# A change to a kernel

A Trainium2 kernel in raw Bass. Each change is traced through the code before it is run; then its result is given, and at the end why.

## The inputs

From the reference program:

~~~python
D_MODEL = 1024
BATCH = 1
SEQ = 512
DEPTH = 1
D_PLE = 256
HEAD_DIM = 64
ROPE_DIM = HEAD_DIM // 4
ROPE_THETA = 500000.0
N_HEADS_A = 8
N_HEADS_B = 8
WIDTH_A = N_HEADS_A * HEAD_DIM
WIDTH_B = N_HEADS_B * HEAD_DIM
N_IDX_HEADS = 8
IDX_DIM = 64
TOPK_MAX = 256
Q_BLOCK = 128
EPS = 1e-6
NEG = -1e30
SPLITS = (WIDTH_A, HEAD_DIM, HEAD_DIM, WIDTH_A,
          N_IDX_HEADS * IDX_DIM, IDX_DIM, N_IDX_HEADS,
          WIDTH_B, WIDTH_B, WIDTH_B, N_HEADS_B, WIDTH_B)
D_IN = sum(SPLITS)
DEPTH_2 = 2
GRID_W = 64
CTX_LEN = 256
D_MIX = D_MODEL
BRANCH_W = D_MIX // 2
A_HEADS = 8
A_QK = BRANCH_W // (2 * A_HEADS)
A_V = 2 * A_QK
CONV_W = 3
C_HEADS = 8
C_HEAD_DIM = BRANCH_W // C_HEADS
NA_KH = 8
NA_KW = 16
D_GROUPS = 8
D_GROUP_W = BRANCH_W // D_GROUPS
ROPE_BASE = 10000.0
N_EVEN = (DEPTH_2 + 1) // 2
N_ODD = DEPTH_2 // 2
EVEN_IN = 8 * BRANCH_W
ODD_IN = 6 * BRANCH_W
_drawn_inputs = setup_inputs
def setup_inputs(seed=0):
    out = dict(first_inputs(seed))
    for name, value in second_inputs(seed + 1).items():
        if name != "x":
            out[name + "_2"] = value
    return out
def setup_inputs(seed=0):
    import zlib
    import numpy as np
    out = dict(_drawn_inputs(seed))
    spreads = {}
    factors = {'g_post': 13.034,
     'g_ple': 17.108,
     'lam_a_2': 64.0,
     'subln_a_2': 34.301,
     'rpb_c_2': 38.17,
     'b_mod_2': 7.485,
     'norm_pre_2': 2.787,
     'norm_post_2': 3.896}
    for name, (base, spread) in spreads.items():
        noise = np.random.default_rng([zlib.crc32(name.encode()), seed]).standard_normal(out[name].shape)
        drawn = base * np.exp(spread * noise) if base else spread * noise
        out[name] = __import__('jax').numpy.asarray(drawn.astype(out[name].dtype))
    for name, factor in factors.items():
        out[name] = (out[name] * factor).astype(out[name].dtype)
    return out
~~~

## The kernel

This version passes the check below. Parts that the changes do not touch are left out, as marked.

~~~python
from contextlib import ExitStack
import numpy as np
import concourse.bass as bass
from concourse import mybir
F32 = mybir.dt.float32
F32R = mybir.dt.float32r
ALU = mybir.AluOpType
ACT = mybir.ActivationFunctionType
AX = mybir.AxisListType
P = 128
S = 512
L = 256
D = 1024
NK = D // P
ST = S // P
# ... lines 16 to 40 left out
NEAR_FROM = (0, 64, 192, 256)
# ... lines 42 to 47 left out
UNITS = {}
_n = 0
for _name, _k in STREAM:
    UNITS[_name] = list(range(_n, _n + _k))
    _n += _k
N_UNITS = _n
GRANULES = []
# ... lines 55 to 62 left out
N_GRANULES = len(GRANULES)
# ... lines 64 to 106 left out
def lay_out(a):
# ... lines 108 to 111 left out
    part = {n: w[:, o[j]:o[j + 1]] for j, n in enumerate(
        ("qa", "ka", "va", "ga", "qi", "ki", "wi", "qb", "kb", "vb", "fb", "gb"))}
# ... lines 114 to 133 left out
    stream = np.zeros((4 * N_GRANULES, P, 512), f)
# ... lines 135 to 144 left out
        stream[places] = chunks[f"mod{l}_{i}"].reshape(NK, P, 512)
    stream = np.ascontiguousarray(
# ... lines 147 to 165 left out
    for t, first in enumerate(NEAR_FROM):
        q, key = place[P * t:P * t + P, None], place[None, first:first + WINDOW]
# ... lines 168 to 181 left out
class Attention:
# ... lines 183 to 188 left out
    def next_preps(self, i):
        length = 4 if self.maps == 2 else 2 * self.tiles
        group, at = divmod(i, length)
        at -= 1 if self.maps == 2 else 2
        return (group + 1, at) if at in (0, 1) and (group + 1) * length < self.steps else None
def build(nc, dram, out):
    with ExitStack() as ctx:
# ... lines 196 to 200 left out
        XH, XL = (sb(n, [P, NK, S], F32R) for n in ("x_high", "x_low"))
        CH, CL = (sb(n, [P, NK, L], F32R) for n in ("ctx_high", "ctx_low"))
# ... lines 203 to 205 left out
        BH, BL = (sb(n, [P, 4, S], F32R) for n in ("b_high", "b_low"))
        B_BOTH = nc.alloc_sbuf_tensor_at("b_both", [P, 8 * S], dtype=F32R, offset=nc.sbuf_base - 4 * 8 * S)
        KH, KL = (sb(n, [P, 4, S + L], F32R) for n in ("k_high", "k_low"))
        QM = sb("q_masked", [P, 4, 2, S], F32R)
        WH, WL = (sb(n, [P, ROOM, 512], F32R) for n in ("w_high", "w_low"))
        RAW = sb("w_raw", [P, 2, 4, 512])
# ... lines 212 to 229 left out
        CHA, CLA = (t[:, :, :].rearrange("p (a two) n -> p a (two n)", two=2) for t in (CH, CL))
# ... lines 231 to 244 left out
        bank_full = [sem(f"bank_full{b}") for b in range(8)]
        bank_free = [sem(f"bank_free{b}") for b in range(8)]
        raw_in = [sem(f"raw_in{s}") for s in range(2)]
        w_hi, w_lo, w_used = sem("w_hi"), sem("w_lo"), sem("w_used")
        named = {}
        def sig(name):
            if name not in named:
                named[name] = sem(name)
            return named[name]
        def tile_in(t):
            return sig(f"x_in{t}" if t < ST else f"ctx_in{t - ST}")
        before, begun, tile_norm = {}, {}, {}
# ... lines 257 to 277 left out
        PLACE, before_in_place = {}, {}
# ... lines 279 to 288 left out
        fills, count, turn = {}, [0] * 8, {}
        unit_done = {}
        fed, ended = {"i": [], "ab": [], "n": [], "e": []}, {}
        closed, closed_at = [], {}
        def filled(eng, key):
            b, n = fills[key]
            eng.wait_ge(bank_full[b], n + 1)
# ... lines 296 to 299 left out
        def frees(ins, key):
            ins.then_inc(bank_free[fills[key][0]], 1)
# ... lines 302 to 318 left out
        PREPS = {}
# ... lines 320 to 329 left out
        def place_before(name, p):
            p, first = p - 4, PREPS["n"] if name == "n" else 0
# ... lines 332 to 437 left out
        N_G = arena(10240, 4, S)
        N_ROW = GROW[:, :, :].rearrange("p a n -> p (a n)")
        N_BROW, N_NROW = (MA[:, 2 * n:2 * n + 2, :].rearrange("p a n -> p (a n)") for n in range(2))
        N_O = arena(8192, ST, D)
# ... lines 442 to 447 stand in the diff
        def _(pe):
            def open_bank(key, b):
                fills[key] = (b, count[b])
                if count[b]:
                    pe.wait_ge(bank_free[b], count[b])
                if b in tied:
                    pe.wait_ge(*tied.pop(b))
                count[b] += 1
                return BANK[b]
            def open_two(key, b):
                open_bank(key, b)
                if count[b + 1]:
                    pe.wait_ge(bank_free[b + 1], count[b + 1])
                tied[b + 1] = (bank_free[b], count[b])
                return PS[:, 512 * b:512 * b + 1024]
# ... lines 463 to 466 left out
            def next_bank(key):
                n = turn[pool[0]] = turn.get(pool[0], -1) + 1
                return open_bank(key, pool[0][n % len(pool[0])])
            def fills_bank(mm, key):
                mm.then_inc(bank_full[fills[key][0]], 1)
            used, tied, unit_read = [0], {}, set()
            by_k = lambda hi, lo, n: [(hi[:, k, :], lo[:, k, :]) for k in range(n)]
            X, C, B, CA = (by_k(*p) for p in ((XH, XL, NK), (CH, CL, NK), (BH, BL, 4), (CHA, CLA, 4)))
# ... lines 475 to 477 left out
            def tiles(chunk, k, x, c=None, part="xc"):
                units, spec = UNITS[chunk], SPEC[chunk]
                u = units[k]
                pe.wait_ge(w_hi, u + 1)
                pe.wait_ge(w_lo, u + 1)
                wh, wl = PLACE[u]
                mine = [i for i, s in enumerate(spec) if s[0][-1] in part or ("x" in part and s[0][-1] != "c")]
                gives_back = part == "xc" or u in unit_read
                unit_read.add(u)
                for i in mine:
# ... lines 488 to 490 left out
                    first, last = kk == 0, kk == len(units) * len(spec) // n_tiles - 1
                    acc = next_bank(key) if first else BANK[fills[key][0]]
                    hi, lo = (c if kind.endswith("c") else x)[kk]
                    if kind == "fc":
                        one, two = slice(a, a + P), slice(a + P, b)
                        for n, (w, r) in enumerate(((wh, hi), (wh, lo), (wl, hi))):
                            pe.matmul(acc[:, 0:L], w[:, one], r, start=(first and n == 0), stop=False)
                        passes = ((wh[:, two], hi), (wh[:, two], lo), (wl[:, two], hi))
# ... lines 499 to 502 left out
                    else:
                        rows = slice(P * j, P * j + P)
# ... lines 505 to 510 left out
                    if last:
                        fills_bank(mm, key)
                        bk, n = fills[key]
                        if i == mine[-1] and gives_back:
                            unit_done[u] = (bank_full[bk], n + 1)
                    elif i == mine[-1] and gives_back:
                        used[0] += 1
                        mm.then_inc(w_used, 1)
                        unit_done[u] = (w_used, used[0])
                    yield
            def slim(chunk):
                units = UNITS[chunk]
                for part, x in enumerate((X, C)):
                    key = (chunk, part)
                    acc = open_bank(key, 6 + part)
                    for k in range(NK):
                        u = units[k // 4]
                        pe.wait_ge(w_hi, u + 1)
                        pe.wait_ge(w_lo, u + 1)
                        w = slice(P * (k % 4), P * (k % 4) + P)
                        wh, wl = (t[:, w] for t in PLACE[u])
                        hi, lo = x[k]
                        o = acc[:, 0:hi.shape[-1]]
                        for n, (l, r) in enumerate(((wh, hi), (wh, lo), (wl, hi))):
                            mm = pe.matmul(o, l, r, start=k == 0 and n == 0, stop=k == NK - 1 and n == 2)
                        if k == NK - 1:
                            fills_bank(mm, key)
                            closed.append(key)
                            if part:
                                unit_done[u] = (bank_full[fills[key][0]], fills[key][1] + 1)
                        elif part and k == 3:
                            used[0] += 1
                            mm.then_inc(w_used, 1)
                            unit_done[u] = (w_used, used[0])
# ... lines 545 to 548 left out
            def stream(*chunks):
                for chunk in chunks:
                    for k in range(len(UNITS[chunk])):
                        yield from tiles(chunk, k, X)
            def feed(phase, pieces, n):
                before = set(unit_done)
                for _ in range(n):
                    next(pieces, None)
                new = set(unit_done) - before
                fed[phase].append(max(new) if new else (fed[phase] or [-1])[-1])
                for chunk, units in UNITS.items():
                    if units[-1] in new:
                        ended[chunk] = (phase, len(fed[phase]) - 1)
                while closed:
# ... lines 563 to 569 stand in the diff
                    mm = pe.matmul(acc[32 * j:32 * j + 32, :], MX[:, 4 * half + j, :], RAW[:, g % 2, j, :],
                                   start=half == 0, stop=half == 1)
                if half:
                    fills_bank(mm, key)
                else:
                    mm.then_inc(sig("mod_half"), 1)
            def modulate_whole(layer, i, bank):
                key = (f"mod{layer}_{i}", 0)
# ... lines 578 to 584 stand in the diff
                    if not half:
                        mm.then_inc(sig("mod_half"), 1)
                fills_bank(mm, key)
            def turn_row(layer, i, acc):
# ... lines 589 to 592 left out
                fills_bank(mm, ("modT", layer, i))
            def turn_due():
                while due:
                    layer, i = due.pop()
                    turn_row(layer, i, next_bank(("modT", layer, i)))
            def gemm(chunk, x, c=None, ready=None, midway=None, part="xc"):
                n = len(UNITS[chunk])
                for k in range(n):
# ... lines 601 to 604 left out
                        modulate(*GUEST[chunk], int(k > 1))
                    if k == min(3, n - 2):
                        turn_due()
                    if k == 5 and midway:
# ... lines 609 to 642 stand in the diff
                    for t in range(tiles):
                        mm = pe.transpose(acc[:, P * t:P * t + P], src[t][:, P * k:P * k + P], ident)
                    fills_bank(mm, (name, k))
            def turn_pairs(name, src, pairs=range(NK // 2)):
                for p in pairs:
                    acc = next_bank((name, p))
# ... lines 649 to 652 left out
                    fills_bank(mm, (name, p))
            def score_pair(keys, banks, prep, t, kh, kl, more=()):
                pe.wait_ge(sig("qm"), prep + 1)
                qh, ql = (q[:, P * t:P * t + P] for q in query_place(prep))
                accs = [open_bank(key, bank)[:, 0:kh.shape[-1]] for key, bank in zip(keys, banks)]
                passes = [(qh, kh), (ql, kh), (qh, kl)]
                for n, (q, k) in enumerate(passes):
                    for hh, acc in enumerate(accs):
                        rows = half_of(hh)
                        mm = pe.matmul(acc, q[rows, :], k[rows, :], start=n == 0, stop=not more and n == 2)
                        if not more and n == 2:
                            fills_bank(mm, keys[hh])
                qm_last[prep] = keys[-1]
                return accs
            pe.wait_ge(sig("ident_in"), 16)
            accs = [next_bank(("xT", k)) for k in range(NK)]
            for t in range(ST):
                pe.wait_ge(sig("xn"), t + 1)
                for k in range(NK):
                    mm = pe.transpose(accs[k][:, P * t:P * t + P], A_X[:, t, P * k:P * k + P], ident)
                    if t == ST - 1:
                        fills_bank(mm, ("xT", k))
            gemm("keys", X, ready=turned("xT"))
            gemm("qi", X)
            unit("qa", 0, X)
            unit("qa", 1, X)
# ... lines 679 to 681 left out
            acc = next_bank(("vw", 0))
            for t in range(ST):
                mm = pe.transpose(acc[:, P * t:P * t + P], A_KF[:, 1, P * t:P * t + P], ident)
            fills_bank(mm, ("vw", 0))
            pool[0] = ALL
            for k in range(2, NK):
                unit("qa", k, X)
            pe.wait_ge(sig("ki_split"), 2)
            pool[0] = UPPER
            pieces, n_pieces = stream("qb", "kb"), 2 * 4 * NK
            for first in range(0, len(INDEX), 4):
                for i in (first, first + 2):
# ... lines 694 to 707 left out
            def score_both(s):
# ... lines 709 to 721 left out
                accs = score_pair(keys, (s % 4, s % 4 + 1), prep_of(name, pr), t, kh, kl, more=name == "b")
                if name == "b":
                    for hh, acc in enumerate(accs):
                        rows, head = slice(64 * hh, 64 * hh + 40), 2 * pr + hh
                        pe.matmul(acc, HEAD_R[rows, head:head + 1].broadcast_to((40, P)), CT[rows, 0:w],
                                  start=False, stop=False)
                    for hh, acc in enumerate(accs):
                        fills_bank(pe.matmul(acc[:, P * t:w], IDENT_R, CAUSAL_R, start=False, stop=True), keys[hh])
            def turn_both(s):
# ... lines 731 to 733 left out
                acc = open_bank(key, 4 + i % 2)
                for kt in range(ATT[name].tile(i) + 1):
                    mm = pe.transpose(acc[:, P * kt:P * kt + P], A_P[:, i % 4, P * kt:P * kt + P], ident)
                fills_bank(mm, key)
            def values_both(n):
# ... lines 739 to 743 left out
                acc = open_bank(key, 5)
                for duo in (d - 1, d):
# ... lines 746 to 748 left out
                    own = slice(P * (duo % 2), P * (duo % 2) + P)
# ... lines 750 to 755 left out
                fills_bank(mm, key)
            pool[0] = LAST
            pieces = stream(*NARROW)
# ... lines 759 to 769 left out
            gemm("mb0", X)
            gemm("mb1", X)
# ... lines 772 to 774 left out
            def turn_input(k):
                if k == 3:
                    pe.wait_ge(sig("p_in"), 16 * ST)
                    turns("pT", ST, M_PIN, range(2))
# ... lines 779 to 785 stand in the diff
                def ready(k):
                    if k in (1, 2):
                        pool[0] = turning
                        turns(name, ST, src, range(2 * k + 2, 2 * k + 4))
                        pool[0] = summing
                    done(k)
# ... lines 792 to 796 left out
            gemm("pg0", X, ready=behind("x1T", rows_of(M_X), (4, 5), pool[0], turned("x1T")))
# ... lines 798 to 806 left out
            by_tiles("pg1", X, last_pair)
            def gate_rows(layer, parts=(4, 5)):
                for i in parts:
                    consumed(pe, (f"mod{layer}_{i}", 0))
                    for v in range(2 - layer):
                        key = ("modG", layer, i, v)
                        acc = next_bank(key)
                        fills_bank(pe.matmul(acc[:, :], SEL[:, 2 + P * v:2 + P * v + P], gate_row(layer, i),
                                             start=True, stop=True), key)
            pe.wait_ge(sig("cT_lo"), NK // 2)
            pool[0] = (5, 7)
            for k in range(NK):
                unit("e_q", k, X, C, "c")
            pool[0] = (4, 6)
            for k in range(4):
                unit("e_k", k, X, C, "c")
# ... lines 823 to 826 left out
            for k in range(4, NK):
                unit("e_k", k, X, C, "c")
            pool[0] = (5, 7, 1, 2)
            gemm("e_q", X, C, ready=behind("x2T", G_XN, (3, 0), pool[0], split("x2T_lo")), part="x")
            pool[0] = (3, 0, 4, 6)
            gemm("e_k", X, C, part="x")
            for k in range(NK):
                pool[0] = (5, 7, 1, 2, 4, 6)
                unit("e_v", k, X, C)
            pool[0] = ALL
            def score_even(s):
                x, pr, t, hh = EVEN[s]
                w, head, c = keys_of(s), 2 * pr + hh, P * t if x else S + P * t
                for kind in "kq":
# ... lines 841 to 847 stand in the diff
                        mm = pe.matmul(acc[:, c0:c1], q, k[:, c0:c1], start=True, stop=True)
                    fills_bank(mm, key)
            def turn_even(s, c):
                pe.wait_ge(sig("e_p"), s + 1)
                key = ("e", "T", s, c)
                acc = open_bank(key, 4)
                for kt in range(c, min(keys_of(s) // P, c + 4)):
                    mm = pe.transpose(acc[:, P * (kt - c):P * (kt - c) + P], map_place(s, 0)[:, P * kt:P * kt + P], ident)
                fills_bank(mm, key)
            def values_even(d):
# ... lines 858 to 865 left out
                acc = open_bank(key, 5)
# ... lines 867 to 871 left out
                fills_bank(mm, key)
            pieces, n = (piece for chunk in SLIM for piece in slim(chunk)), len(EVEN)
            for s in range(n):
# ... lines 875 to 885 left out
                if s in TURN_AFTER:
                    turn_row(*TURN_AFTER[s], open_bank(("modT", *TURN_AFTER[s]), 5))
            pool[0] = APART_E
            turn_even(n - 3, 0)
            unit("gc", 0, X, C)
            turn_even(n - 3, 4)
            unit("gc", 1, X, C)
            turn_even(n - 2, 0)
            values_even(n // 2 - 2)
            unit("gc", 2, X, C)
            turn_even(n - 2, 4)
            unit("gc", 3, X, C)
            turn_even(n - 1, 0)
            unit("gc", 4, X, C)
            turn_even(n - 1, 4)
            for k in range(5, NK):
                unit("gc", k, X, C)
                if k == 5:
                    values_even(n // 2 - 1)
                if k >= 5:
                    for i in range(2 * (k - 5), 2 * (k - 5) + 2):
                        pe.wait_ge(sig("sq"), i + 1)
                        key = ("ms", SIX[i])
                        acc = open_bank(key, 4 + i % 2)
                        fills_bank(pe.matmul(acc[:, :], square("ones_blk"), E_SQ[:, SIX[i], :], start=True, stop=True), key)
            pool[0] = GATED
            for _ in zip(tiles("e_ga", 0, X, C), tiles("e_ga", 1, X, C)):
# ... lines 913 to 916 left out
            for k in range(2, NK):
                unit("e_ga", k, X, C)
                if k == 4:
                    pool[0] = MEANS
                    gate_rows(0, (5,))
                    pool[0] = GATED
            mixed = [(BH[:, k, :], BL[:, k, :]) for k in range(4)] + X[:4]
            mixed_c = [(KH[:, k, 0:L], KL[:, k, 0:L]) for k in range(4)] + C[:4]
# ... lines 925 to 931 stand in the diff
            pool[0] = (5, 4)
            for k in range(4):
                unit("eo1", k, mixed, mixed_c, "c")
            pe.wait_ge(sig("x3n"), ST)
# ... lines 936 to 938 left out
            for k in range(4, NK):
                unit("eo1", k, mixed, mixed_c, "c")
# ... lines 941 to 946 left out
            gemm("n_q", X, ready=behind("x3T", G_X3N, (2, 6), pool[0], split("x3T_lo")), midway=turn_context)
            pe.wait_ge(sig("c3T_lo"), NK // 2)
            pool[0] = (5, 4, 2, 6, 3, 7, 0)
            gemm("n_k", X, C)
            pool[0] = (1, 5, 4, 2, 6, 3)
            gemm("n_v", X, C)
# ... lines 953 to 955 left out
            def score_near(d):
# ... lines 957 to 959 left out
                accs = [open_bank(key, 2 * (d % 2) + hh) for hh, key in enumerate(keys)]
                qh, ql = (q[:, P * t:P * t + P] for q in query_place(prep_of("n", pr)))
                first = NEAR_FROM[t]
                parts = ((slice(0, WINDOW), slice(first, first + WINDOW)), (slice(WINDOW, WINDOW + L), slice(S, S + L)))
                for out, of in parts:
                    kh, kl = KH[:, pr, of], KL[:, pr, of]
                    for n, (q, k) in enumerate(((qh, kh), (ql, kh), (qh, kl))):
                        for hh, acc in enumerate(accs):
                            rows = half_of(hh)
                            mm = pe.matmul(acc[:, out], q[rows, :], k[rows, :], start=n == 0, stop=n == 2)
                            if out.start and n == 2:
                                fills_bank(mm, keys[hh])
# ... lines 972 to 975 left out
            def turn_near(s):
                pe.wait_ge(sig("n_p"), s + 1)
                key, p = ("n", "T", s), N_P[s % 4]
                acc = open_bank(key, 4)
                for n in range(4):
                    mm = pe.transpose(acc[:, P * n:P * n + P], p[:, P * n:P * n + P], ident)
                fills_bank(mm, key)
            def values_near(d):
# ... lines 984 to 992 left out
                acc = open_bank(key, 5)
                for n, v in enumerate(near_values(t)):
# ... lines 995 to 998 left out
                fills_bank(mm, key)
            pool[0] = LAST
            steps = ATT["n"].steps
            pieces, n_pieces, n_feeds = stream("gn0", "gn1", "gd0", "gd1"), 4 * 4 * 4, steps + 2
# ... lines 1003 to 1012 left out
            gemm("ud", X)
            gate_rows(1)
            gemm("dft", B, ready=turned("ud"))
            for j in range(4):
                consumed(pe, ("dft", j))
                acc = next_bank(("fmix", j))
                pe.matmul(acc[:, 0:HALF + 1], square("dft_c"), N_F[:, j, 0:HALF + 1], start=True, stop=True)
                fills_bank(pe.matmul(acc[:, HALF + 1:S], square("dft_s"), N_F[:, j, HALF + 1:S], start=True, stop=True),
# ... lines 1021 to 1037 stand in the diff
        def _(pool):
# ... lines 1039 to 1046 stand in the diff
            def low_query(name, pr):
                p = prep_of(name, pr)
                high, out = query_place(p)
                pool.wait_ge(sig("qm_hi"), p + 1)
# ... lines 1051 to 1057 left out
            for s in range(len(BOTH)):
                if s % 8 == 2 and s // 8 < 7:
                    group = s // 8 + 1
                    low_query("ab"[group // 4], group % 4)
# ... lines 1062 to 1085 left out
        columns_of = lambda rows, t: rows.rearrange("(r c) n -> c r n", c=COLUMNS)[16 * t:16 * t + 16]
        @block.sync
        def _(sp):
            for t in range(ST):
                sp.dma_start(A_X[:, t, :], dram["x"][P * t:P * t + P, :]).then_inc(sig(f"x_in{t}"), 16)
            def stacked(kind, head):
# ... lines 1092 to 1094 left out
                for m in range(2):
                    for n, part in enumerate(parts):
# ... lines 1097 to 1102 left out
            def stacks(step):
                if step < 0:
                    consumed(sp, ("e_k", 4))
                    sp.wait_ge(sig("ke_lo"), 1)
                    sp.wait_ge(sig("q_low"), 1)
# ... lines 1108 to 1111 left out
                if step == 1:
                    consumed(sp, ("e_k", 5))
                    sp.wait_ge(sig("ke_lo"), 4)
                    sp.wait_ge(sig("q_low"), 4)
# ... lines 1116 to 1120 left out
                if step == PAIR_STEPS + 1:
# ... lines 1122 to 1124 left out
                    for hh in range(2):
                        sp.wait_ge(sig(f"k_stacked{hh}"), 96 * 3)
                    stacked("q", 5)
                if step == 2 * PAIR_STEPS - 1:
                    for hh in range(2):
                        sp.wait_ge(sig(f"q_stacked{hh}"), 96 * 3)
# ... lines 1131 to 1133 left out
            def swap(chunk, src, out):
                for at in (0, 64):
                    for a, b in ((0, 8), (8, 0)):
                        sp.dma_start(out[at + a:at + a + 8], src[at + b:at + b + 8]).then_inc(sig(f"{chunk}_swapped"), 16)
            STACK_STEPS = (-1, 1, PAIR_STEPS - 2, PAIR_STEPS + 1, 2 * PAIR_STEPS - 1)
            made = 0
            def split_in(u):
                if u <= UNITS["ub_0"][-1]:
                    return 0
                return min([f // 2 + 1 for f, last in enumerate(fed["e"]) if last + ROOM >= u], default=len(EVEN))
# ... lines 1144 to 1147 left out
            for g in range(N_GRANULES):
# ... lines 1149 to 1152 left out
                if g == 2:
                    sp.dma_start(SQC[:, 1:, :], dram["squares"][1:].rearrange("a p n -> p a n")).then_inc(sig("consts_in"), 16)
                    sp.dma_start(SEL[:, :], dram["sel"]).then_inc(sig("consts_in"), 16)
                    sp.dma_start(LAM[:, :], dram["lam"].broadcast_to((P, P))).then_inc(sig("consts_in"), 16)
                    sp.dma_start(TAB[:, :, :], dram["tables"][0:2].rearrange("a p n -> p a n")).then_inc(sig("tab_a_in"), 16)
                if g == granule_of(UNITS["qi"][0]) + 2:
                    sp.wait_ge(sig("swap_clear"), 1)
                    consumed(sp, ("keys", 0))
                    swap("keys", A_KF[:, 0, :], K_SWAPPED)
                if g == granule_of(UNITS["qa"][0]) + 2:
                    sp.wait_ge(sig("ct_hi"), 2)
                    sp.wait_ge(sig("ct_lo"), 2)
                    for j in range(4):
                        consumed(sp, ("qi", j))
                    swap("qi", A_QI, A_SWAPPED)
                if g == granule_of(UNITS["qb"][0]) + 2:
                    sp.wait_ge(sig("rope_a_out"), 5)
                    for j in range(4):
                        consumed(sp, ("qa", j))
                    swap("qa", A_QA, A_SWAPPED)
                if g >= 2 and GRANULES[g - 2][0] == "w":
                    done = 4 * (GRANULES[g - 2][1] + 1)
                    sp.wait_ge(w_hi, done)
                    sp.wait_ge(w_lo, done)
                elif g >= 2:
                    _, mod, half = GRANULES[g - 2]
                    if half:
# ... lines 1180 to 1185 stand in the diff
                for c in range(2 if t < ST - 1 else 1):
                    part = slice(512 * c, 512 * c + 512)
                    sp.wait_ge(sig("x4"), 2 * t + c + 1)
                    sp.dma_start(columns_of(out, t)[:, :, part], N_O[:, t, part]).then_inc(sig("stored"), 16)
        scr = lambda c, n=1: SM[:, c:c + n]
        @block.scalar
        def _(act):
            at = [0]
            def high(upto):
# ... lines 1195 to 1202 stand in the diff
                    at[0] += 1
            def ahead(chunk):
                high(UNITS[chunk][-1] + ROOM - 1)
            def link(ins):
# ... lines 1207 to 1210 left out
            def rms(name, n, src, ready, junk, c=SSQ, each=False):
                squares_summed, b = stage("squares_summed", name, n)
                for t in range(n):
# ... lines 1214 to 1217 left out
                    if each:
                        root_made, r = stage("root_made", name, n)
                        act.wait_ge(squares_summed, b + t + 1)
                        act.activation(scr(c + t), scr(c + t), ACT.Sqrt, bias=col("eps"), scale=1.0 / D)\
# ... lines 1222 to 1226 left out
                act.activation(scr(c, n), scr(c, n), ACT.Sqrt, bias=col("eps"), scale=1.0 / D)\
                   .then_inc(root_made, 1)
            def norm_tile(name, t, src, c):
# ... lines 1230 to 1232 left out
                act.activation(scr(c + t), scr(c + t), ACT.Sqrt, bias=col("eps"), scale=1.0 / D)\
# ... lines 1234 to 1261 left out
            act.dma_start(COLS[:, :], dram["cols"]).then_inc(sig("cols_in"), 16)
            act.dma_start(ident, dram["squares"][0]).then_inc(sig("ident_in"), 16)
# ... lines 1264 to 1296 left out
            for c, q, scale in (("qi", A_QI, 1.0), ("qa", A_QA, -0.125)):
# ... lines 1298 to 1304 left out
                if c == "qi":
                    high(UNITS["qa"][5])
                    act.wait_ge(sig("rope_a_out"), 1)
                    for i, own in KEY_HALVES:
                        for rows in (own, half_of(1) if own == half_of(0) else half_of(0)):
                            act.copy(BH[rows, i, :], A_KF[own, 0, :]).then_inc(sig("ki_hi"), 1)
# ... lines 1311 to 1388 left out
            for s in range(len(BOTH) + 5):
# ... lines 1390 to 1400 left out
                if s % 8 == 1 and s // 8 < 7:
                    group = s // 8 + 1
                    (prep_a if group < 4 else prep_b)(group % 4)
            for t in range(ST):
                act.dma_start(M_PIN[t], dram["p"][P * t:P * t + P, :]).then_inc(sig("p_in"), 16)
# ... lines 1406 to 1442 left out
            high(UNITS["wo1"][3])
            act.wait_ge(sig("mrg_lo"), 8)
            for t in range(ST):
                act.dma_start(M_X[:, t, :], dram["x"][P * t:P * t + P, :]).then_inc(sig(f"x_in{t}"), 16)
            for r, v in enumerate((M_GPOST, M_GPLE)):
                act.dma_start(v, dram["rows"][r:r + 1, :].broadcast_to((P, D))).then_inc(sig("norm_rows_in"), 16)
            high(UNITS["wo1"][6])
# ... lines 1450 to 1452 left out
            high(UNITS["wo1"][-1])
            for t in range(ST):
                consumed(act, ("wo0", t))
                consumed(act, ("wo1", t))
# ... lines 1457 to 1459 left out
            for c in range(2):
                if c:
                    act.wait_ge(sig("x1"), ST)
                    for t in range(LT):
                        act.dma_start(G_CX[:, t, :], dram["ctx"][P * t:P * t + P, :]).then_inc(sig(f"ctx_in{t}"), 16)
# ... lines 1465 to 1468 left out
            for k in range(NK):
# ... lines 1470 to 1474 left out
            def affine_pairs(name):
                for p in range(NK // 2):
# ... lines 1477 to 1490 left out
            high(UNITS["pg1"][-1])
            affine_pairs("cT")
            for t in range(ST):
# ... lines 1494 to 1499 stand in the diff
                act.wait_ge(sig("ge"), 5 + t)
                norm_tile("e", t, M_E[t], 4)
            high(UNITS["e_k"][5])
# ... lines 1503 to 1507 left out
            def affine_split(name, halfway):
                for k in range(NK):
# ... lines 1510 to 1513 left out
            for t in range(ST):
                act.dma_start(dram["x2"][P * t:P * t + P, :], M_X[:, t, :]).then_inc(sig("x2_out"), 16)
            act.dma_start(TAB[:, :, :], dram["tables"][2:4].rearrange("a p n -> p a n")).then_inc(sig("tab_e_in"), 16)
# ... lines 1517 to 1542 left out
            def exps_even(s, m):
# ... lines 1544 to 1549 left out
                b = fills[key][0]
# ... lines 1551 to 1604 left out
            act.dma_start(E_BROW, dram["rows"][4:5, :].broadcast_to((P, D))).then_inc(sig("gate_rows0_in"), 16)
            act.dma_start(E_NROW, dram["rows"][2:3, :].broadcast_to((P, D))).then_inc(sig("gate_rows0_in"), 16)
# ... lines 1607 to 1651 left out
            def x3_ready(t):
                act.wait_ge(sig("x3"), t + 1)
                act.dma_start(dram["x3"][P * t:P * t + P, :], E_O[:, t, :]).then_inc(sig("x3_out"), 16)
# ... lines 1655 to 1680 left out
            for h in range(2):
                act.dma_start(PAIR_BIAS(h), dram["bias"][h]).then_inc(sig(f"bias_in{h}"), 16)
# ... lines 1683 to 1687 left out
            for i in range(6):
                ps = filled(act, ("n_k", i))
                p = 2 * (i - 4)
                hi, k = (KH[:, i, 0:S], ps) if i < 4 else (KH[:, p:p + 2, S:S + L], pair(ps))
                act.copy(hi, k).then_inc(sig("nk_hi"), 1)
# ... lines 1693 to 1701 left out
            def exps_n(i, t):
# ... lines 1703 to 1707 left out
                if t == ST - 1 and i // (2 * ST) + 1 < HEADS // 2:
                    h = 2 * (i // (2 * ST)) + hh
                    act.dma_start(PAIR_BIAS(h), dram["bias"][h + 2]).then_inc(sig(f"bias_in{hh}"), 16)
# ... lines 1711 to 1761 left out
            act.dma_start(N_BROW, dram["rows"][5:6, :].broadcast_to((P, D))).then_inc(sig("gate_rows1_in"), 16)
            act.dma_start(N_NROW, dram["rows"][3:4, :].broadcast_to((P, D))).then_inc(sig("gate_rows1_in"), 16)
# ... lines 1764 to 1781 left out
            for t in range(3):
                act.dma_start(N_X[:, t, :], columns_of(dram["x3"], t)).then_inc(sig(f"x_in{t}"), 16)
            act.dma_start(N_QT[:, 0:2, :].rearrange("p a n -> p (a n)"), columns_of(dram["x3"], 3)).then_inc(sig("x_in3"), 16)
            high(UNITS["oo1"][-1])
# ... lines 1786 to 1790 left out
            act.activation(scr(95), scr(95), ACT.Sqrt)
            for t in range(ST):
                ps = filled(act, ("oo1", t))
                act.activation(M_JUNK[:, 0:512], ps[:, :], ACT.Square, accum_out=scr(8 + t)).then_inc(sig("out_squared"), 1)
                act.wait_ge(sig("out_squared"), ST + t + 1)
                act.activation(scr(8 + t), scr(8 + t), ACT.Sqrt, bias=scr(SSQ + t), scale=1.0 / D).then_inc(sig("out_root"), 1)
            act.wait_ge(sig("x4"), 2 * ST)
            act.dma_start(columns_of(out, ST - 1)[:, :, 512:], N_O[:, ST - 1, 512:]).then_inc(sig("stored"), 16)
            act.wait_ge(sig("stored"), 2 * 16 * ST)
        @block.vector
        def _(dve):
            dve_step = [0]
            def link(ins):
                dve_step[0] += 1
                ins.then_inc(sig("dve_step"), 1)
                dve.wait_ge(sig("dve_step"), dve_step[0])
# ... lines 1807 to 1835 left out
            def low(out, x, hi, hi_name, n):
                dve.wait_ge(sig(hi_name), n)
                return dve.tensor_tensor(out, x, hi.bitcast(F32), ALU.subtract)
# ... lines 1839 to 1847 left out
            for k in range(NK):
# ... lines 1849 to 1860 left out
            dve.tensor_reduce(scr(80, 2), lam4[:, :, 0, :], AX.X, ALU.add).then_inc(sig("lam_dot"), 1)
# ... lines 1862 to 2045 left out
            for c, name, q, g, hi, lo in (("ga", "oa", A_QA, GA, BH, BL), ("gb", "ob", A_QB, GB, CHA, CLA)):
# ... lines 2047 to 2051 left out
                for j in range(4):
                    dve.wait_ge(sig(f"{name}_g"), j + 1)
                    low(lo[:, j, :], q[:, j, :], hi[:, j, :], f"{name}_hi", j + 1).then_inc(sig(f"{name}_lo"), 1)
# ... lines 2055 to 2077 left out
                frees(dve.tensor_copy(M_O[:, t, 512:1024], ps[:, :]), ("wo1", t))
# ... lines 2079 to 2376 left out
INPUTS = ("stream", "x", "ctx", "p", "cols", "rows", "squares", "tables", "sel", "lam", "bias")
def kernel(**inputs):
# ... lines 2379 to 2382 left out
    dram = {n: nc.dram_tensor(n, arrays[n].shape, F32, kind="ExternalInput").ap() for n in INPUTS}
    for n in ("x2", "x3"):
        dram[n] = nc.dram_tensor(n + "_kept", (S, D), F32, kind="Internal").ap()
# ... lines 2386 to 2389 left out
~~~

## The check

Each version is built for the chip and then run in the instruction-level simulator with its race detector on. The run must end, and the outputs must be finite and agree with the reference within bounds. A version can fail by a data race, a semaphore race, a deadlock, NaN or inf, wrong values, a read of memory that it has not written, or a refusal by the build. The simulator fills memory that was never written with NaN and refuses most reads of bytes that still belong to an earlier tile.

## Change 1, to the kernel above

~~~diff
--- before.py
+++ after.py
@@ -442,6 +442,7 @@
         N_X = arena(3072, 3, D)
         gate_row = lambda layer, i: (MROW if layer else GROW)[:, i % 2, :]
         PAIR_BIAS = lambda h: N_B[:, 4 * (h % 2):4 * (h % 2) + 4, :].rearrange("p t n -> p (t n)")
+        landed = lambda g, part=3: 16 * (part + 1) if g == 0 else 16 * (g // 2 + (1 if g % 2 else 4))
         qm_last = {}
         IDENT_R, CAUSAL_R, HEAD_R = MASKR[:, 0:P], MASKR[:, P:2 * P], MASKR[:, 2 * P:]
         @block.tensor
@@ -563,7 +564,7 @@
                     closed_at[closed.pop(0)] = (phase, len(fed[phase]) - 1)
             def modulate(layer, i, half):
                 g = GRANULE["m", (layer, i), half]
-                pe.wait_ge(raw_in[g % 2], 16 * (g // 2 + 1))
+                pe.wait_ge(raw_in[g % 2], landed(g))
                 key = (f"mod{layer}_{i}", 0)
                 acc = BANK[fills[key][0]] if half else next_bank(key)
                 for j in range(4):
@@ -578,7 +579,7 @@
                 acc = open_bank(key, bank)
                 for half in range(2):
                     g = GRANULE["m", (layer, i), half]
-                    pe.wait_ge(raw_in[g % 2], 16 * (g // 2 + 1))
+                    pe.wait_ge(raw_in[g % 2], landed(g))
                     for j in range(4):
                         mm = pe.matmul(acc[32 * j:32 * j + 32, :], MX[:, 4 * half + j, :], RAW[:, g % 2, j, :],
                                        start=half == 0, stop=half == 1)
@@ -609,34 +610,36 @@
                         midway()
                 if chunk in GUEST and GUEST[chunk][1] < 4:
                     due.append(GUEST[chunk])
-            def by_tiles(chunk, x, after=None, gives_back=True):
+            def by_tiles(chunk, x, after=None, gives_back=True, together=1):
                 units = UNITS[chunk]
-                for t in range(ST):
-                    rows = slice(P * t, P * t + P)
-                    acc = next_bank((chunk, t))
-                    ks = [*range(4, NK), *range(4)] if t == ST - 1 else range(NK)
+                for first in [0, *range(together, ST)]:
+                    group = range(together) if first == 0 else (first,)
+                    accs = {t: next_bank((chunk, t)) for t in group}
+                    ks = [*range(4, NK), *range(4)] if ST - 1 in group else range(NK)
                     for k in ks:
                         u = units[k]
-                        if t == 0:
+                        if first == 0:
                             pe.wait_ge(w_hi, u + 1)
                             pe.wait_ge(w_lo, u + 1)
                             unit_read.add(u)
                         (hi, lo), (wh, wl) = x[k], PLACE[u]
-                        for n, (l, w) in enumerate(((hi, wh), (hi, wl), (lo, wh))):
-                            mm = pe.matmul(acc[:, :], l[:, rows], w, start=k == ks[0] and n == 0,
-                                           stop=k == ks[-1] and n == 2)
-                        if k == ks[-1]:
-                            fills_bank(mm, (chunk, t))
-                            bk, n = fills[chunk, t]
-                            done = (bank_full[bk], n + 1)
-                        elif t == ST - 1 and gives_back:
-                            used[0] += 1
-                            mm.then_inc(w_used, 1)
-                            done = (w_used, used[0])
-                        if t == ST - 1 and gives_back:
-                            unit_done[u] = done
+                        for t in group:
+                            rows = slice(P * t, P * t + P)
+                            for n, (l, w) in enumerate(((hi, wh), (hi, wl), (lo, wh))):
+                                mm = pe.matmul(accs[t][:, :], l[:, rows], w, start=k == ks[0] and n == 0,
+                                               stop=k == ks[-1] and n == 2)
+                            if k == ks[-1]:
+                                fills_bank(mm, (chunk, t))
+                                bk, n = fills[chunk, t]
+                                done = (bank_full[bk], n + 1)
+                            elif t == ST - 1 and gives_back:
+                                used[0] += 1
+                                mm.then_inc(w_used, 1)
+                                done = (w_used, used[0])
+                            if t == ST - 1 and gives_back:
+                                unit_done[u] = done
                     if after:
-                        after(t)
+                        after(first)
             def turns(name, tiles, src, ks):
                 for k in ks:
                     acc = next_bank((name, k))
@@ -779,7 +782,7 @@
                     turn[ALL] -= 2
             gemm("bb1", CA, ready=turn_input)
             gemm("wo0", X, ready=split("mrg_lo"))
-            by_tiles("wo1", X)
+            by_tiles("wo1", X, together=2)
             gemm("ple0", B, ready=turned("pT"))
             gemm("ple1", B)
             def behind(name, src, turning, summing, done):
@@ -841,7 +844,7 @@
                     pe.wait_ge(sig(f"{kind}_stacked{hh}"), 96 * (pr + 1))
                 for m in range(2):
                     key = ("e", "S", s, m)
-                    acc = (open_two if x else open_bank)(key, 2 * m)
+                    acc = open_two(key, 2 * m) if x else open_bank(key, 2 * m + s % 2)
                     q, k = stack("q", head, m)[0:96, c:c + P], stack("k", head, m)[0:96]
                     for c0 in range(0, w, 512):
                         c1 = min(c0 + 512, w)
@@ -925,7 +928,7 @@
             pool[0] = (3, 7, 4, 5, 6)
             gemm("eo0", mixed, mixed_c, ready=lambda k: pe.wait_ge(sig("mix_lo"), 3 * (k // 2) + 3), part="x")
             pool[0] = (0, 1, 2, 6, 4)
-            by_tiles("eo1", mixed, lambda t: turn_due(), gives_back=False)
+            by_tiles("eo1", mixed, lambda t: turn_due(), gives_back=False, together=2)
             pool[0] = (3, 7)
             for k in range(NK):
                 unit("eo0", k, mixed, mixed_c, "c")
@@ -1021,17 +1024,7 @@
                            ("fmix", j))
             mixed = [(KH[:, k, 0:S], KL[:, k, 0:S]) for k in range(4)] + X[4:]
             gemm("oo0", mixed, ready=split("nix_lo"))
-            for t in range(ST):
-                rows = slice(P * t, P * t + P)
-                acc = next_bank(("oo1", t))
-                for k, u in enumerate(UNITS["oo1"]):
-                    if t == 0:
-                        pe.wait_ge(w_hi, u + 1)
-                        pe.wait_ge(w_lo, u + 1)
-                    (hi, lo), (wh, wl) = mixed[k], PLACE[u]
-                    for n, (l, w) in enumerate(((hi, wh), (hi, wl), (lo, wh))):
-                        mm = pe.matmul(acc[:, :], l[:, rows], w, start=k == 0 and n == 0, stop=k == NK - 1 and n == 2)
-                fills_bank(mm, ("oo1", t))
+            by_tiles("oo1", mixed, gives_back=False, together=2)
         SSQ, NEGMAX, ROWSUM, RINV, TOP8 = 0, 16, 24, 32, 40
         QUERIES = {"a": A_QA, "b": A_QB, "n": N_QT}
         @block.gpsimd
@@ -1039,8 +1032,8 @@
             def low_weights(first, last):
                 for u in range(first, last + 1):
                     g = granule_of(u)
-                    if u % 4 == 0:
-                        pool.wait_ge(raw_in[g % 2], 16 * (g // 2 + 1))
+                    if u % 4 == 0 or g == 0:
+                        pool.wait_ge(raw_in[g % 2], landed(g, u % 4))
                     pool.wait_ge(w_hi, u + 1)
                     pool.tensor_tensor(PLACE[u][1], RAW[:, g % 2, u % 4, :],
                                        PLACE[u][0].bitcast(F32), ALU.subtract).then_inc(w_lo, 1)
@@ -1180,6 +1173,10 @@
                         filled(sp, ("mod%d_%d" % mod, 0))
                     else:
                         sp.wait_ge(sig("mod_half"), MODS.index(mod) + 1)
+                if g == 0:
+                    for n in range(4):
+                        sp.dma_start(RAW[:, 0, n, :], dram["stream"][0][:, 512 * n:512 * n + 512]).then_inc(raw_in[0], 16)
+                    continue
                 sp.dma_start(RAW[:, g % 2, :, :].rearrange("p a n -> p (a n)"),
                              dram["stream"][g]).then_inc(raw_in[g % 2], 16)
             for t in range(ST):
@@ -1195,8 +1192,8 @@
                 while at[0] <= min(upto, N_UNITS - 1):
                     u = at[0]
                     g = granule_of(u)
-                    if u % 4 == 0:
-                        act.wait_ge(raw_in[g % 2], 16 * (g // 2 + 1))
+                    if u % 4 == 0 or g == 0:
+                        act.wait_ge(raw_in[g % 2], landed(g, u % 4))
                     if before_in_place[u] is not None:
                         act.wait_ge(*unit_done[before_in_place[u]])
                     act.copy(PLACE[u][0], RAW[:, g % 2, u % 4, :]).then_inc(w_hi, 1)
@@ -1494,6 +1491,7 @@
                 if t == 3:
                     high(UNITS["e_k"][0])
                 gate_out(4 + t)
+                act.activation(scr(95), scr(95), ACT.Sqrt)
                 if t:
                     x2_squared(t - 1)
                 high(UNITS["e_q"][min(3 * t + 1, 7)] if t < 3 else UNITS["e_k"][3])
~~~

### Trace

1. The hunks, in order.
- `landed`: a new helper giving wait values on `raw_in[0]` and `raw_in[1]`.
- `modulate` and `modulate_whole`: the PE waits on `raw_in` take `landed(g)`.
- `by_tiles`: gains `together`. The first group may hold several tiles in several banks, and `w_used`, `unit_done` and `bank_full` are touched per tile.
- `wo1`: called with `together=2`.
- `score_even`: the one-bank context case moves from bank `2 * m` to `2 * m + s % 2`.
- `eo1`: called with `together=2`, and `turn_due` runs after each group.
- `oo1`: the hand-written loop is replaced by `by_tiles(..., gives_back=False, together=2)`.
- `low_weights` on gpsimd: a wait per unit for granule 0.
- sync: granule 0 becomes four DMAs into `RAW[:, 0, n, :]`, each adding 16 to `raw_in[0]`.
- `high` on ACT: a wait per unit for granule 0.
- ACT: a dummy `Sqrt` on `scr(95)` inside the loop over t near `gate_out(4 + t)`.

2. The arithmetic of `landed`. The old scheme gave granule g one increment of 16, and the wait was `16 * (g // 2 + 1)`. Now granule 0 gives 64. For g = 2 the total is 64 + 16 = 80, and `16 * (1 + 4)` = 80. For g = 4 it is 96, and `16 * (2 + 4)` = 96. For g = 1 it is 16 and for g = 3 it is 32, both unchanged. For g = 0 the default part 3 gives 64. Parts 0 to 3 give 16, 32, 48 and 64. Totals agree, so no wait is unreachable and none of the later ones is short.

3. The slices. `dram["stream"][0]` was copied to `RAW[:, 0, :, :]` flattened as `p (a n)`, with 4 × 512 columns. Four pieces of `512 * n:512 * n + 512` go to `RAW[:, 0, n, :]`, so every byte is the same. The `continue` comes after the `g == 2` style blocks and skips only the old DMA for g = 0. Left-out lines of the loop lie above the hunk, so they are not skipped.

4. Do the intermediate values name a particular piece? sync issues, with no wait between them:
`for n in range(4): sp.dma_start(RAW[:, 0, n, :], ...).then_inc(raw_in[0], 16)`.
ACT reads unit 0 after `act.wait_ge(raw_in[g % 2], landed(g, u % 4))`, which is `raw_in[0] >= 16`. Unit 1 waits for 32, unit 2 for 48 and unit 3 for 64. gpsimd waits for the same values.

Each DMA covers 128 partitions and therefore runs on k = 16 SDMA engines, each posting its own +1 when its share lands. By the Trainium skill's page "DMA: Bandwidth & Descriptors", completion is not FIFO per issuing engine, and two DMAs in flight on one semaphore can let a wait for `16 * (k + 1)` pass before DMA k has fully landed.

Example: engines 0 to 7 finish pieces 0 and 1 before engines 8 to 15 finish piece 0. Then `raw_in[0]` = 8 + 8 = 16. `act.wait_ge(raw_in[0], 16)` passes, while partitions 64 to 127 of `RAW[:, 0, 0, :]` are not written. `act.copy(PLACE[0][0], RAW[:, 0, 0, :])` reads them.

5. Does another wait close this? In `high`, ACT has `before_in_place[u]`, which concerns the earlier occupant of the weight slot and not the arrival of raw data. `pool.wait_ge(w_hi, u + 1)` follows the ACT copy, which itself relies on the ambiguous value. Only unit 3, at 64, equals the sum of everything issued on `raw_in[0]`, because granule 2 is issued after `sp.wait_ge(w_hi, done)` and `sp.wait_ge(w_lo, done)` with `done` = 4. So units 0, 1 and 2 are covered by nothing. The waits at 16, 32 and 48 can be met by different sets of increments. That is the form of a semaphore race and does not depend on timing for a detector that reasons about order.

6. Is such a partial wait found among the printed unchanged lines? The x tiles use `sig(f"x_in{t}")`, one semaphore per tile. `p_in` is waited for once at `16 * ST`, the whole sum. `stacks` does `sp.wait_ge(sig(f"k_stacked{hh}"), 96 * 3)` before it issues `stacked("q", 5)`. The old `raw_in` had one DMA in flight per slot. The printed lines hold to one pending count per semaphore wherever a partial value is used. The new granule 0 departs from that.

7. `by_tiles` with `together=2`. `[0, *range(2, 4)]` is [0, 2, 3], with groups (0, 1), (2,) and (3,). Banks are opened in tile order 0, 1, 2, 3. For group (0, 1), k runs 0 to 7, and each tile starts at k = 0, n = 0 and stops at k = 7, n = 2, in its own bank. The two open groups do not share a zero region. For t = 3, ks is 4..7, 0..3, with start at k = 4 and stop at k = 3. `unit_done` is set only for t = 3, the last reader, so the slot release remains sound. With `together=1` the list is [0, 1, 2, 3] and `after(first)` receives the old t, so `pg1` is unchanged.

8. `eo1` and `oo1`. `after` now runs for 0, 2 and 3. `turn_due` empties `due` at its first call, so its row now follows two tiles, with its bank taken from `next_bank` under `bank_free` waits. Whether the consumers' order on DVE fits the new rotation rests on left-out lines. `oo1` accumulates the same products, with t = 3 in another order. The removed block's `w_hi` and `w_lo` waits reappear under `first == 0`.

9. `score_even`. For a context step, odd s uses banks 1 and 3. If `open_two` used the pair before, `tied[b + 1]` makes `open_bank` wait on `bank_free[b]`, so the wide tile is released first. A later `open_two` waits on `bank_free[b + 1]` with `count[b + 1]`. ACT takes the bank by `b = fills[key][0]`, so it follows the move. The remaining reads are left out.

10. The dummy `Sqrt` reads and writes `scr(95)` in place. Its first writer is left out. The printed end of the kernel uses the same form once. The fp32 SBUF operands are legal for ACT. Nothing further can be shown from the printed lines.

11. Weighing. The certain fault is the four unordered DMAs counted on `raw_in[0]` with waits at 16, 32 and 48. It stands at the first weight units, ahead of the changed PE loops and of `scr(95)`. The stale read of RAW is its consequence, and the ambiguous wait is met first. The bank changes closed on `bank_free` and `tied` as far as printed. The forecast is a semaphore race at the first waits for granule 0.

Verdict before the run: it fails with a semaphore race (chance of passing: 10 in 100).

### Result

The version failed with a semaphore race.

~~~text
SemaphoreRace: Pool (I-8998) waits for semaphore $116 raw_in0 >= 16, which can be met by SP (I-9804) (incremented it to 16) and also by SP (I-9807) (incremented it to 64): on hardware the wait may pass after either.
~~~

## Trying a fix

Steps 4 and 5 found this fault. Pool I-8998 is the granule 0 wait for `raw_in[0] >= 16` in `low_weights`; SP I-9804 and I-9807 fit the piece DMAs, credited with 16 and 64. Each piece must be issued after the earlier pieces' full count; that needs no further semaphore.

~~~diff
--- before.py
+++ after.py
@@ -1176,4 +1176,6 @@
                 if g == 0:
                     for n in range(4):
+                        if n:
+                            sp.wait_ge(raw_in[0], 16 * n)
                         sp.dma_start(RAW[:, 0, n, :], dram["stream"][0][:, 512 * n:512 * n + 512]).then_inc(raw_in[0], 16)
                     continue
~~~

Piece n now starts only after `raw_in[0]` holds `16 * n`, so its increments follow all that a wait for 16, 32 or 48 counted. The totals 64 and 80 and `landed` stay, and no semaphore is added. SP waits only on its own earlier DMAs, so no cycle arises. The price is that the pieces no longer overlap. The bank orders of `wo1`, `eo1` and `oo1` or the dummy `Sqrt` may still hide a second fault; a pass is more likely than not. Chance of passing: 73 in 100.

The patched version passed the check.

The run bears out the cause and shows no second fault; the patched version was not run on a chip. The patch removes the ambiguity but adds more order than needed. "Each piece must be issued after the earlier pieces' full count" is too strong: a semaphore per piece would remove the ambiguity as well, where the kernel has semaphores to spare for it. The patch gives up the overlap of the four pieces, and granule 1, issued after piece 3, now waits behind the count of 48 too.

## Why change 1 failed

The deciding rule is in the Trainium skill's page "DMA: Bandwidth & Descriptors": when two DMAs in flight share a semaphore, a wait for the first one's count can pass before that DMA has fully landed, because early engine completions of the second fill the count. Before the change granule 0 was one DMA, and granule 2 was issued after the waits for `w_hi` and `w_lo`.

A chip could be harmed too: that page reports stale partitions observed on trn2 from such sharing. This kernel was not run there.

The trace in hindsight. The forecast was right. Steps 4 and 5 decided it, and both hold. Step 6 claims too much even for the printed lines: the PE wait for `96 * (pr + 1)` on `sig(f"{kind}_stacked{hh}")` uses partial values too, and much of what orders the copies it counts is left out. Steps 8, 9 and 10 left the DVE order, the readers of the moved bank and the first writer of `scr(95)` open. The patched version keeps the `by_tiles` grouping, the `2 * m + s % 2` banks and the extra `Sqrt`, and it passed, so the check found no fault in those three as they stand together; no run tested one of them alone.

To carry over. When one DMA is split into several that count on the same semaphore, check for each wait that every increment it does not count is ordered after the wait or after the increments it counts. Where that fails, a semaphore per DMA or an ordered issue mends it.
